# A change to a kernel

A Trainium2 kernel in raw Bass. Each change is traced through the code before it is run; then its result is given, and at the end why.

## The inputs

From the reference program:

~~~python
D_MODEL = 1024
BATCH = 1
SEQ = 256
DEPTH = 2
N_HEADS_ATTN = 8
HEAD_DIM = 64
N_KV_GROUPS = 2
HEADS_PER_GROUP = N_HEADS_ATTN // N_KV_GROUPS
D_ATTN = N_HEADS_ATTN * HEAD_DIM
D_KV = N_KV_GROUPS * HEAD_DIM
D_CONV = D_MODEL - D_ATTN
CONV_WIDTH = 3
CMP_BLOCK = 32
CMP_STRIDE = 16
CMP_OVERLAP = CMP_BLOCK // CMP_STRIDE
CMP_HIDDEN = 256
SEL_BLOCK = 64
SEL_RATIO = SEL_BLOCK // CMP_STRIDE
N_SELECT = 16
WINDOW = 512
Q_BLOCK = 128
ROPE_THETA = 500000.0
ROPE_DIM = HEAD_DIM // 4
D_FF = 2816
N_GATES = 3 * N_HEADS_ATTN
D_IN_PROJ = D_ATTN + 6 * D_KV + N_GATES + 3 * D_CONV
EPS = 1e-6
NEG_INF = -1e30
FORCE_SCORE = 1e9
MAX_POS_OFFSET = 1024
SCALE = 1.0 / math.sqrt(HEAD_DIM)
DEPTH_2 = 1
GRID_W = 64
CTX_LEN = 256
N_MOD = 6
F_GROUPS = 8
F_GROUP_DIM = 128
F_WIDTH = F_GROUPS * F_GROUP_DIM
D_INNER = 2 * D_MODEL
N_HEADS = D_INNER // HEAD_DIM
N_GROUPS = 4
HEADS_PER_GROUP_2 = N_HEADS // N_GROUPS
D_STATE = 128
BC_WIDTH = N_GROUPS * D_STATE
CONV_K = 5
CHUNK = 128
def setup_inputs(seed=0):
    out = dict(first_inputs(seed))
    for name, value in second_inputs(seed + 1).items():
        if name != "x":
            out[name + "_2"] = value
    return out
def setup_inputs(seed=0):
    import zlib
    import numpy as np
    out = dict(_drawn_inputs(seed))
    spreads = {}
    factors = {'cmp_pe_k': 8.0,
     'cmp_pe_v': 3.398,
     'ctx_2': 8.0,
     'c_ctx_2': 6.061,
     'b_mod_2': 3.707,
     'norm1_w_2': 7.136,
     'norm2_w_2': 3.548,
     'conv_b_2': 8.0,
     'd_skip_2': 64.0,
     'ssd_norm_w_2': 8.0,
     'b_router_2': 8.0,
     'b_gate_up_2': 8.0,
     'b_down_2': 42.027}
    for name, (base, spread) in spreads.items():
        noise = np.random.default_rng([zlib.crc32(name.encode()), seed]).standard_normal(out[name].shape)
        drawn = base * np.exp(spread * noise) if base else spread * noise
        out[name] = __import__('jax').numpy.asarray(drawn.astype(out[name].dtype))
    for name, factor in factors.items():
        out[name] = (out[name] * factor).astype(out[name].dtype)
    return out
~~~

## The kernel

This version passes the check below. Parts that the changes do not touch are left out, as marked.

~~~python
import numpy as np
import concourse.bass as bass
from concourse import mybir
F32 = mybir.dt.float32
F32R = mybir.dt.float32r
I32 = mybir.dt.int32
U32 = mybir.dt.uint32
ALU = mybir.AluOpType
ACT = mybir.ActivationFunctionType
AX = mybir.AxisListType
P = 128
SEQ = 256
MT = SEQ // P
D = 1024
KD = D // P
# ... lines 16 to 18 left out
CHUNK = 4096
RING = 3
HALF = CHUNK // 2
N_HI = 4
H, DK, G = 8, 64, 2
D_FF = 2816
N_GU = D_FF // 512
FF_TAIL = D_FF - 512 * N_GU
KF = D_FF // P
N_DOWN = -(-KF // 4)
# ... lines 29 to 32 left out
ROPE_HALF = 8
Z_COLS = 1304
assert FF_TAIL == 256 and KF == 22
# ... lines 36 to 38 left out
NH2, HD2, NG2, NSTATE = 32, 64, 4, 128
BC = NG2 * NSTATE
OFF_BF, OFF_BB, OFF_DT = 2048, 2560, 3072
# ... lines 42 to 47 stand in the diff
    "mixer_dve": "angle rotated dup u xb cmp_hidT cmp_vb cmp_s cmp_step cmp_sub cmp_p conv att_step mod_copied mod_added att_sum cmp_added u_scaled o_scaled",
    "mixer_pe": "cmp_turned cmp_kv cmp_scores cmp_p_turned cmp_o mod_turned xc_first bg_first",
    "mixer_act": "rope cmp_hid gates cmp_exp cmp_pT cmp_o_out kT kc2 qT",
    "second_dve": "mod_T tap cx_lo dt xw_c xw h1 h_decayed decay yo y_sum y z_mul AB_even uT_lo y_lo hx_lo g0 gated mix mix_lo o_gained",
# ... lines 52 to 57 left out
}.items() for name in names.split()}
# ... lines 59 to 67 left out
    def up(self, name, *key):
        step = 16 if name.startswith("dma_") else 1
        sem = self.sem(name)
        count = self.n[SHARED.get(name, name)] = self.n[SHARED.get(name, name)] + step
        if key:
            assert (name, key) not in self.marks, (name, key)
            self.marks[name, key] = count
        return sem, step
    def at(self, name, *key, back=0):
        sem, n = self.sem(name), self.known.get((name, key), 1)
        return sem, self.value(name, n, back)
# ... lines 79 to 99 left out
def view(t, off, *dims):
    n = int(np.prod(dims))
    a = t[:, off:off + n]
    if len(dims) == 1:
        return a
    names = "abcd"[:len(dims)]
    return a.rearrange(f"p ({' '.join(names)}) -> p {' '.join(names)}", **dict(zip(names, dims)))
# ... lines 107 to 129 left out
def constants_2():
# ... lines 131 to 138 left out
    c["slot"] = np.tile(i[None, :], (P, 1))
# ... lines 140 to 150 left out
    at, off = {}, 0
    for k, v in c.items():
        at[k] = (off, v.shape[1])
        off += v.shape[1]
    return at, np.concatenate([v.astype(np.float32) for v in c.values()], axis=1)
# ... lines 156 to 170 left out
class Half:
    def __init__(self, h, k, width, chunk, j):
        self.h, self.buf, self.k, self.width, self.chunk, self.j = h, h % N_HI, k, width, chunk, j
# ... lines 174 to 179 stand in the diff
        self.s = Signals(nc, known)
        self.stat = self.sb("stat", [P, 64])
        self.rope = self.sb("rope", [P, 2, MT, ROPE_HALF])
        ring_f, ring_r = self.both("ring", RING * CHUNK)
        self.ring = [ring_f[:, i * CHUNK:(i + 1) * CHUNK] for i in range(RING)]
        self.ring_lo = [ring_r[:, i * CHUNK:(i + 1) * CHUNK] for i in range(RING)]
        self.split_f, split_r = self.both("split", N_HI * HALF)
        self.split = [split_r[:, i * HALF:(i + 1) * HALF] for i in range(N_HI)]
        self.bank = [nc.alloc_psum_tensor(f"bank{i}", [P, 512], F32) for i in range(8)]
        self.x = self.sb("x", [P, MT, D])
        self.xf, self.xr = self.both("xT", 2 * KD * SEQ)
        self.xT = [view(self.xr, j * KD * SEQ, KD, SEQ) for j in range(2)]
# ... lines 192 to 194 left out
        self.cols = self.sb("cols", [P, D])
# ... lines 196 to 206 left out
        at = self.nc.sbuf_base
# ... lines 208 to 213 left out
    def plan_stream(self):
        t = self.t
        self.chunks, self.halves, self.in_slot, self.used, self.n_slots = [], [], [None] * RING, {}, RING
        n_ffn = 2 * N_GU + 1 + N_DOWN
        for layer in range(DEPTH):
            for part in range(3):
                if part == 1:
                    self.plan_mixer(t["stream1"][layer, n_ffn:n_ffn + 10], t["stream2"][6 * layer:6 * layer + 6])
                    continue
                at = 0 if part == 0 else n_ffn + 10
                for c in range(2 * N_GU + 1):
                    self.add_chunk(t["stream1"][layer, at + c], KD, 512, True)
                for c in range(N_DOWN):
                    n = min(4, KF - 4 * c)
# ... lines 228 to 238 stand in the diff
            self.add_chunk(t["stream2"][c], 4, D, True)
        self.raw = [chunk for chunk in self.chunks if not chunk.halves]
        self.pe_raw = self.pe_half = self.act_half = self.dve_half = 0
    def plan_mixer(self, own, mod):
        for c, w in enumerate((512, 512, Z_COLS - 1024, 512, 512)):
            self.add_chunk(own[c, :, 0:KD * w], KD, w, True)
        for c in range(2):
            self.add_chunk(own[6 + c], 16, CMP_HIDDEN, False)
        self.add_chunk(own[5], KD, 512, True)
        for c in range(6):
            self.add_chunk(mod[c], KD, 512, False)
            if c == 3:
                u_part = self.add_chunk(own[9], 4, D, True)
                self.used[u_part.c] = u_part.c + 2.5
        self.add_chunk(own[8], 4, D, True)
    def add_chunk(self, src, kt, width, split, by_column=False):
        slot = min(range(self.n_slots), key=lambda i: self.used[self.in_slot[i].c] if self.in_slot[i] else i - RING)
        chunk = self.in_slot[slot] = Chunk(len(self.chunks), src, kt, width, slot, self.in_slot[slot])
        self.used[chunk.c] = chunk.c
        self.chunks.append(chunk)
        if split:
            n = 2 if kt * width > HALF else 1
            for j in range(n):
                half = Half(len(self.halves), kt if by_column else kt // n, width // n if by_column else width, chunk, j)
                chunk.halves.append(half)
                self.halves.append(half)
        return chunk
    def sp_stream(self):
        sp, up = self.nc.sync, self.s.up
# ... lines 268 to 276 stand in the diff
                n = half.k * half.width
                if half.h:
                    sp.dma_start(self.ring[ch.slot][:, half.j * HALF:half.j * HALF + n],
                                 ch.src[:, half.j * n:(half.j + 1) * n]).then_inc(*up(f"dma_ring{ch.slot}_{half.j}", ch.c))
    def free_at(self, chunk, j):
        return self.s.at("half_used", chunk.halves[min(j, len(chunk.halves) - 1)].h) if chunk.halves else self.raw_at(chunk.c)
    def raw_at(self, c):
        return self.s.at("raw_used", c)
    def raw_up(self, c):
        return self.s.up("raw_used", c)
    def part(self, half, ring):
        return ring[half.chunk.slot][:, half.j * HALF:half.j * HALF + half.k * half.width]
    def act_split(self, n=1):
        act, at, up = self.nc.scalar, self.s.at, self.s.up
        for half in self.halves[self.act_half:self.act_half + n]:
            if half.h == 0:
                act.wait_ge(*at("dma_first_half", 0))
            else:
                act.wait_ge(*at(f"dma_ring{half.chunk.slot}_{half.j}", half.chunk.c))
            if half.h >= N_HI:
                act.wait_ge(*at("half_used", half.h - N_HI))
            hi = self.split[half.buf][:, 0:half.k * half.width]
            act.copy(hi, self.part(half, self.ring)).then_inc(*up("half_hi", half.h))
# ... lines 300 to 311 stand in the diff
        if wait:
            self.pe_wait_half(half)
# ... lines 314 to 326 stand in the diff
        return mm
    def pe_wide(self, actT, banks, freed, turned=None):
        pe, at, up = self.nc.tensor, self.s.at, self.s.up
        k0 = 0
        while k0 < KD:
            half, w = self.pe_take()
            for m in range(MT):
# ... lines 334 to 337 left out
                for k in range(half.k):
                    mm = self.matmul3(self.bank[banks[m]][:, 0:half.width], actT,
                                      (slice(None), k0 + k, slice(m * P, (m + 1) * P)), w, (slice(None), k),
# ... lines 341 to 345 left out
        pe, at, up = self.nc.tensor, self.s.at, self.s.up
# ... lines 347 to 367 left out
    def pe_deep(self, actT, kt, part_ready, st, between, inside=None):
        pe, at, up = self.nc.tensor, self.s.at, self.s.up
# ... lines 370 to 385 left out
        self.mm = self.matmul3(self.bank[2 * m + h][:, :], actT, (slice(None), k_at, slice(m * P, (m + 1) * P)),
                               w, (slice(None), k, slice(h * 512, (h + 1) * 512)), k_at == k_first, k_at == k_last)
    def pe_last(self, actT, k0, st, part_ready, inside=None):
        pe, at, up = self.nc.tensor, self.s.at, self.s.up
        parts = [self.pe_take(wait=False) for j in range(2)]
        a, b = self.tiles
        if self.next is None:
# ... lines 393 to 395 left out
        for i, (j, k, m) in enumerate(order):
# ... lines 397 to 400 left out
                pe.wait_ge(*at(*part_ready(m, k0 + 2 * j + k)))
            for h in range(2):
                self.pe_deep_part(actT, k0 + 2 * j + k, None, m, h, w, k, k0 + 3)
# ... lines 404 to 410 stand in the diff
            elif j not in [o[0] for o in order[i + 1:]]:
                mm.then_inc(*up("half_used", half.h))
        return "half_used", half.h
    def act_rstd(self, st, src, width, col):
        act, at, up = self.nc.scalar, self.s.at, self.s.up
        for m in range(MT):
            if m:
                act.wait_ge(*at("sum_sq", st, m - 1))
            act.activation(self.squares[:, 0:width], src[:, m, :], ACT.Square, scale=width ** -0.5,
                           accum_out=self.stat[:, col + m:col + m + 1]).then_inc(*up("sum_sq", st, m))
    def pool_rstd(self, st, col):
        pool, at, up = self.nc.gpsimd, self.s.at, self.s.up
        s = self.stat[:, col:col + MT]
        pool.wait_ge(*at("sum_sq", st, MT - 1))
        pool.tensor_scalar(s, s, EPS, None, ALU.add).then_inc(*up("mean_sq", st))
        pool.wait_ge(*at("mean_sq", st))
        pool.tensor_tensor(s, s, self.stat[:, 62:62 + MT], ALU.pow).then_inc(*up("rstd", st))
    def pool_rstd_of(self, st, col, m):
        pool, at, up = self.nc.gpsimd, self.s.at, self.s.up
# ... lines 430 to 435 left out
        act, at, up = self.nc.scalar, self.s.at, self.s.up
# ... lines 437 to 440 left out
        dve, at, up = self.nc.vector, self.s.at, self.s.up
# ... lines 442 to 444 left out
    def pe_turn(self, st, src, kt, waits):
        pe, at, up = self.nc.tensor, self.s.at, self.s.up
# ... lines 447 to 458 left out
        act, at, up = self.nc.scalar, self.s.at, self.s.up
# ... lines 460 to 470 left out
    def dve_turn_lo(self, st, gain, dst, kt):
        dve, at, up = self.nc.vector, self.s.at, self.s.up
        for q in range(kt // 2):
            b = 4 + q % 4
            dve.wait_ge(*at("turn_hi", st, q))
            if gain is None:
                both = self.bank[b][:, :].rearrange("p (k n) -> p k n", k=2)
                dve.tensor_tensor(dst[1][:, 2 * q:2 * q + 2, :], both, dst[0][:, 2 * q:2 * q + 2, :].bitcast(F32),
                                  ALU.subtract).then_inc(*up("turn_lo", st, q))
# ... lines 480 to 486 left out
        pe, at, up = self.nc.tensor, self.s.at, self.s.up
# ... lines 488 to 493 left out
        act, at, up = self.nc.scalar, self.s.at, self.s.up
# ... lines 495 to 499 left out
    def dve_turn_x(self, st, gain, m, h):
        dve, at, up = self.nc.vector, self.s.at, self.s.up
        dve.wait_ge(*at("turn_hi", st, m, h))
        for k in range(4):
            to = (slice(None), 4 * h + k, slice(m * P, (m + 1) * P))
# ... lines 505 to 509 left out
        act, at, up = self.nc.scalar, self.s.at, self.s.up
# ... lines 511 to 522 left out
        pool, at, up = self.nc.gpsimd, self.s.at, self.s.up
# ... lines 524 to 529 left out
    def dve_joint(self, st):
        dve, at, up = self.nc.vector, self.s.at, self.s.up
        dve.wait_ge(*at("dma_row", st))
        for m in self.tiles:
            for h in range(2):
                cols = slice(h * 512, (h + 1) * 512)
                dve.wait_ge(*at("post_sq", st, m, h))
                dve.tensor_tensor(self.hout[:, m, cols], self.bank[2 * m + h][:, :], self.row[:, cols],
                                  ALU.mult).then_inc(*up("hout", st, m, h))
            dve.wait_ge(*at("post_rstd", st, m))
            for h in range(2):
                cols = slice(h * 512, (h + 1) * 512)
                dve.wait_ge(*at("hout", st, m, h))
# ... lines 543 to 553 left out
        self.hout = view(self.work, off + 4096, MT, D)
# ... lines 555 to 561 left out
        at = self.layer * N_LAYER_COLS + LAYER_COLS[name][0]
        return self.cols[:, at:at + 8]
    def pool_ffn(self, st, before, post_row):
        if before:
            self.nc.gpsimd.wait_ge(*self.s.at("x_new", before, self.tiles_in[1], 1))
# ... lines 567 to 572 left out
        pe, at, up = self.nc.tensor, self.s.at, self.s.up
# ... lines 574 to 609 left out
    def act_ffn(self, st):
        act, at, up = self.nc.scalar, self.s.at, self.s.up
# ... lines 612 to 628 left out
        for i in range(N_GU + 1):
            width = 512 if i < N_GU else FF_TAIL
# ... lines 631 to 642 left out
            self.act_split(1 if i < N_GU else 2)
            if i == 1 and not self.before:
# ... lines 645 to 652 left out
                self.act_scaled("ctx", self.ctx, self.ctx, 2)
        hidden_hi(N_GU, FF_TAIL)
        if self.last_ffn:
# ... lines 656 to 662 stand in the diff
    def dve_ffn(self, st):
        dve, at, up = self.nc.vector, self.s.at, self.s.up
        if not self.before:
            self.dve_split(1)
            dve.wait_ge(*at("dma_first", 0))
            dve.wait_ge(*at("dma_cols", 0))
            for h in range(2):
                if h:
                    self.dve_split(1)
                for m in range(MT):
                    self.dve_turn_x(st, self.gain, m, h)
        self.dve_split(2)
        if not self.before:
            self.dve_rope()
        def hidden_lo(i, width):
            for j2 in range(0, width // P, 2):
# ... lines 679 to 681 left out
                dve.tensor_tensor(lo, self.bank[6 + q % 2][:, :].rearrange("p (a b) -> p a b", a=2), hi.bitcast(F32),
                                  ALU.subtract).then_inc(*up("hT_lo", st, q))
        for i in range(N_GU + 1):
            width = 512 if i < N_GU else FF_TAIL
# ... lines 686 to 690 left out
            for m in range(MT):
                up_part = (self.bank[self.up_banks(i)[m]][:, :] if i < N_GU
                           else self.bank[self.gate_banks(i)[m]][:, width:2 * width])
                dve.wait_ge(*at("silu", st, i, m))
                dve.scalar_tensor_tensor(self.hid[i % 2][:, m, 0:width], up_part, self.stat[:, m:m + 1],
                                         self.sig[i % 2][:, m, 0:width], ALU.mult, ALU.mult).then_inc(*up("hid", st, i, m))
            if i:
                hidden_lo(i - 1, 512)
            self.dve_split(1 if i < N_GU else 2)
# ... lines 700 to 702 left out
                self.dve_scaled("ctx", self.ctx, self.ctx, 2)
        hidden_lo(N_GU, FF_TAIL)
        if self.last_ffn:
# ... lines 706 to 713 stand in the diff
    def ffn(self, st, before, pre, post_row, following):
        self.ffn_views()
        self.st, self.last_ffn = st, following is None
        self.before, self.gain, self.next = before, self.gain_of(pre), following
        self.tiles_in, self.tiles = (1, 0) if before and before[0] == "m" else (0, 1), (0, 1)
        self.gate_done, self.up_done = [None] * (N_GU + 1), [None] * (N_GU + 1)
        self.pool_ffn(st, before, post_row)
# ... lines 721 to 724 left out
        act, at, up = self.nc.scalar, self.s.at, self.s.up
# ... lines 726 to 737 left out
        dve, at, up, last = self.nc.vector, self.s.at, self.s.up, self.s.last
# ... lines 739 to 769 left out
    def dve_rotate(self, dst, src, m, nh, tmp, key):
        dve, up, last = self.nc.vector, self.s.up, self.s.last
        cos, sin = (spread(self.rope[:, i, m, :], 1, nh) for i in range(2))
        x1, x2 = src[:, :, 0:ROPE_HALF], src[:, :, ROPE_HALF:2 * ROPE_HALF]
# ... lines 774 to 777 left out
        dve.tensor_tensor(dst[:, :, 0:ROPE_HALF], t[0], t[1], ALU.subtract).then_inc(*up("rotated"))
# ... lines 779 to 781 left out
        at = [0]
# ... lines 783 to 805 left out
        at[0] = scratch
# ... lines 807 to 809 left out
        self.hout = view(self.work, 1024, MT, D)
# ... lines 811 to 815 left out
    def pool_mixer(self, st, before, post_row, conv_row):
        pool, at, up = self.nc.gpsimd, self.s.at, self.s.up
        pool.wait_ge(*at("x_new", before, 1, 1))
# ... lines 819 to 839 left out
        for i, src in enumerate(srcs):
# ... lines 841 to 844 left out
        pe, at, up, bank = self.nc.tensor, self.s.at, self.s.up, self.bank
# ... lines 846 to 862 left out
        pe, at, up, bank = self.nc.tensor, self.s.at, self.s.up, self.bank
        b, m, g = self.units[i]
        pe.wait_ge(*at("p", st, i))
        for half in range(2):
# ... lines 867 to 876 left out
        pe, at, up = self.nc.tensor, self.s.at, self.s.up
# ... lines 878 to 889 left out
        pe, at, up, bank, ident = self.nc.tensor, self.s.at, self.s.up, self.bank, self.ident
# ... lines 891 to 944 left out
        pe, at, up = self.nc.tensor, self.s.at, self.s.up
# ... lines 946 to 948 left out
        for j, (half, w) in enumerate(self.bg_parts):
# ... lines 950 to 958 left out
        pe, up = self.nc.tensor, self.s.up
# ... lines 960 to 966 left out
        pe, at = self.nc.tensor, self.s.at
# ... lines 968 to 972 left out
        pe, at, up = self.nc.tensor, self.s.at, self.s.up
# ... lines 974 to 982 left out
        pe, at, up = self.nc.tensor, self.s.at, self.s.up
        pe.wait_ge(*at("p", st, 7))
        pe.wait_ge(*at("turn_lo", (st, "u"), 1))
        half, w = self.pe_take()
# ... lines 987 to 994 left out
    def pe_compress(self, st):
        pe, at, up, bank = self.nc.tensor, self.s.at, self.s.up, self.bank
        pe.wait_ge(*at("xb", st))
        pe.wait_ge(*at("kc2", st, 0))
        chunks = [self.pe_take_raw() for kv in range(2)]
        for j in range(16):
            for kv in range(2):
                ch, w = chunks[kv]
                mm = pe.matmul(bank[6][32 * kv:32 * kv + 32, 0:CMP_HIDDEN],
                               self.xb[kv][:, j].rearrange("p a b -> p (a b)"), w[:, j, :], start=(j == 0), stop=(j == 15))
                if j == 15:
                    mm.then_inc(*self.raw_up(ch.c))
        self.cmp_chunk = [ch.c for ch, w in chunks]
    def pe_compressed_turn(self, st):
        pe, at, up = self.nc.tensor, self.s.at, self.s.up
# ... lines 1010 to 1016 left out
        pe, at, up, bank = self.nc.tensor, self.s.at, self.s.up, self.bank
# ... lines 1018 to 1027 left out
        pe, at, up, bank = self.nc.tensor, self.s.at, self.s.up, self.bank
# ... lines 1029 to 1039 left out
        pe, at, up = self.nc.tensor, self.s.at, self.s.up
# ... lines 1041 to 1047 left out
        pe, at, up = self.nc.tensor, self.s.at, self.s.up
# ... lines 1049 to 1052 left out
    def pe_mod(self, st, n):
        pe, at, up, bank = self.nc.tensor, self.s.at, self.s.up, self.bank
        c = self.mod_at + n
        ch, w = self.pe_take_raw()
# ... lines 1057 to 1065 left out
        mm.then_inc(*self.raw_up(ch.c))
        self.mod_chunk[c] = ch.c
    def pe_mod_turn(self, st, n):
        pe, at, up, bank = self.nc.tensor, self.s.at, self.s.up, self.bank
# ... lines 1070 to 1073 left out
        elif n in (3, 4):
# ... lines 1075 to 1079 left out
    def dve_mod(self, n):
        dve, at, up = self.nc.vector, self.s.at, self.s.up
        c = self.mod_at + n
        dve.wait_ge(*self.raw_at(self.mod_chunk[c]))
# ... lines 1084 to 1087 left out
        dve, at, up = self.nc.vector, self.s.at, self.s.up
# ... lines 1089 to 1095 left out
        act, at, up = self.nc.scalar, self.s.at, self.s.up
# ... lines 1097 to 1109 left out
        act, up = self.nc.scalar, self.s.up
# ... lines 1111 to 1113 left out
        act, at = self.nc.scalar, self.s.at
# ... lines 1115 to 1120 left out
        act, at, up = self.nc.scalar, self.s.at, self.s.up
# ... lines 1122 to 1125 left out
    def act_mixer(self, st):
        act, at, up, bank = self.nc.scalar, self.s.at, self.s.up, self.bank
# ... lines 1128 to 1154 left out
        act.wait_ge(*self.raw_at(self.cmp_chunk[0]))
        act.wait_ge(*self.raw_at(self.cmp_chunk[1]))
# ... lines 1157 to 1194 left out
        act, at, up = self.nc.scalar, self.s.at, self.s.up
# ... lines 1196 to 1200 left out
        act, at, up = self.nc.scalar, self.s.at, self.s.up
# ... lines 1202 to 1207 left out
    def dve_turn_o(self, st, m):
        dve, at, up = self.nc.vector, self.s.at, self.s.up
        dve.wait_ge(*at("turn_hi", (st, "o"), m))
        for k in range(4):
            to = (slice(None), k, slice(m * P, (m + 1) * P))
# ... lines 1213 to 1216 left out
        dve, at, up = self.nc.vector, self.s.at, self.s.up
# ... lines 1218 to 1221 left out
        act, at, up = self.nc.scalar, self.s.at, self.s.up
# ... lines 1223 to 1231 left out
        dve, at, up = self.nc.vector, self.s.at, self.s.up
# ... lines 1233 to 1241 left out
        dve, at, up = self.nc.vector, self.s.at, self.s.up
# ... lines 1243 to 1251 left out
        dve, at, up, last = self.nc.vector, self.s.at, self.s.up, self.s.last
# ... lines 1253 to 1270 left out
        dve, at, up = self.nc.vector, self.s.at, self.s.up
# ... lines 1272 to 1279 left out
        dve, at, up, last, bank = self.nc.vector, self.s.at, self.s.up, self.s.last, self.bank
# ... lines 1281 to 1371 left out
        dve, at, up = self.nc.vector, self.s.at, self.s.up
# ... lines 1373 to 1378 left out
        dve, at, up = self.nc.vector, self.s.at, self.s.up
# ... lines 1380 to 1383 left out
    def dve_compressed_scores(self, st):
        dve, at, up, last, att = self.nc.vector, self.s.at, self.s.up, self.s.last, self.att
# ... lines 1386 to 1398 left out
        dve.tensor_tensor(s3, s3, smax.unsqueeze(2).broadcast_to([P, 16, NCP]), ALU.subtract).then_inc(*up("cmp_sub", st))
    def dve_compressed_p(self, st):
        dve, at, up, last, att = self.nc.vector, self.s.at, self.s.up, self.s.last, self.att
# ... lines 1402 to 1417 left out
        pool, at, up, last = self.nc.gpsimd, self.s.at, self.s.up, self.s.last
# ... lines 1419 to 1429 left out
        dve, at, up = self.nc.vector, self.s.at, self.s.up
# ... lines 1431 to 1435 left out
        self.before, self.next = before, following
# ... lines 1437 to 1443 left out
    def second_views(self):
        def w(off, *dims):
            return view(self.work, off, *dims)
        def wr(off, *dims):
            return view(self.work_r, off, *dims)
# ... lines 1449 to 1453 left out
        at = -(-(1024 + n2 + N_COLS_2) // 32) * 32
# ... lines 1455 to 1458 left out
        self.g1, self.g2 = self.row, self.cols
        self.ctx = w(20480, MT, D)
# ... lines 1461 to 1476 stand in the diff
        self.y = w(18432, MT, D_INNER)
        self.yo, self.cbT = w(22528, 512), [w(23040 + i * P, P) for i in range(2)]
        self.dec = [w(11264 + i * 512, 4, P) for i in range(2)]
        self.B = w(0, 2, BC)
        self.BT = [view(self.xf, d * 2048, NG2, SEQ) for d in range(2)]
        self.CT = [view(self.xf, d * 2048 + 1024, NG2, SEQ) for d in range(2)]
# ... lines 1483 to 1510 left out
        pool, up, t = self.nc.gpsimd, self.s.up, self.t
# ... lines 1512 to 1516 left out
        act, at, up = self.nc.scalar, self.s.at, self.s.up
# ... lines 1518 to 1521 left out
        for src, dst in ((self.ident, self.ident_r), (self.con["neg_f"], self.neg_r[0]), (self.con["neg_b"], self.neg_r[1])):
# ... lines 1523 to 1578 left out
    def dve_context_lo(self):
        dve, at, up = self.nc.vector, self.s.at, self.s.up
        dve.wait_ge(*at("cx_hi", 0))
        dve.wait_ge(*self.raw_at(self.dt_chunk[0]))
        dve.tensor_tensor(self.cx[1], self.src[0], self.cx[0].bitcast(F32), ALU.subtract).then_inc(*up("cx_lo", 0))
# ... lines 1584 to 1590 stand in the diff
        return self.s.at("half_used", self.conv_half[n]) if n % 2 else self.s.at("conv_mm", n)
    def pe_conv(self, n):
        pe, at, up = self.nc.tensor, self.s.at, self.s.up
        if n % 2 == 0:
# ... lines 1595 to 1604 stand in the diff
            pe.wait_ge(*at("hx_lo" if n else "cx_lo", 0))
        x, cols = self.conv_src(n), slice(n % 2 * P, (n % 2 + 1) * P)
        for k in range(KD):
            for i, (y, z) in enumerate(((0, 0), (0, 1), (1, 0))):
# ... lines 1609 to 1613 left out
    def pe_conv_turn(self, n):
# ... lines 1615 to 1617 left out
        before = [i for i in range(n) if i % 2 == n % 2 and self.conv_turns(i)]
        pe.wait_ge(*(at("turn_out", before[-1]) if before else at("hout", self.before, 1, n)))
# ... lines 1620 to 1631 left out
    def act_conv(self, n):
        act, at, up = self.nc.scalar, self.s.at, self.s.up
        kind, a, j, block = self.blocks[n]
        act.wait_ge(*at("tap", n))
# ... lines 1636 to 1651 left out
    def dve_conv(self, n):
# ... lines 1653 to 1656 left out
        for tap in (0, 1, 3, 4):
            s = tap - 2
            to = acc[:, max(0, -s):SEQ - max(0, s)]
            if tap:
                dve.wait_ge(*last("tap"))
            dve.scalar_tensor_tensor(to, src[:, max(0, s):SEQ - max(0, -s)], wt[:, tap:tap + 1], to, ALU.mult,
# ... lines 1663 to 1675 stand in the diff
        pe.wait_ge(*at("dt", "dA", s))
        for t in range(MT):
            for d, tri in ((0, self.con["tri_f"]), (1, self.con["tri_b"])):
                c0 = (2 * t + d) * NH2
                pe.matmul(bank[5][:, c0:c0 + NH2], tri, dA[:, t, d, :], start=True, stop=True)
        pe.matmul(bank[5][:, 128:256], self.con["ones"], flat(dA), start=True, stop=True).then_inc(*up("cumsum", s))
    def act_softplus(self, s):
        act, at, up, last = self.nc.scalar, self.s.at, self.s.up, self.s.last
        tmp = self.tmp2
        act.wait_ge(*at("dt", "raw", s))
        act.activation(tmp, flat(self.T[s]["dt"]), ACT.Abs).then_inc(*up("softplus"))
        act.wait_ge(*last("softplus"))
        act.activation(tmp, tmp, ACT.Exp, scale=-1.0).then_inc(*up("softplus"))
        if s == 0:
            act.activation(self.a_neg, self.col2["a_log"], ACT.Exp).then_inc(*up("softplus"))
        act.wait_ge(*last("softplus"))
        act.activation(tmp, tmp, ACT.Ln, bias=1.0).then_inc(*up("softplus", s))
    def act_dt(self, s):
        act, at, up = self.nc.scalar, self.s.at, self.s.up
        T = self.T[s]
        act.wait_ge(*at("dt", "ends", s))
        if s:
            act.activation(flat(T["nb"]), flat(T["nb"]), ACT.Ln).then_inc(*up("d_exp"))
            act.activation(flat(T["d_in"]), flat(T["acs"]), ACT.Exp).then_inc(*up("d_exp"))
            act.activation(flat(T["d_all"]), flat(T["d_all"]), ACT.Exp).then_inc(*up("d_exp"))
        act.activation(flat(T["dX"]), flat(T["dX"]), ACT.Exp).then_inc(*up("d_exp", s))
    def dve_dt_raw(self, s):
        dve, up = self.nc.vector, self.s.up
        dve.wait_ge(*self.raw_at(self.dt_chunk[s]))
        dve.tensor_tensor(self.T[s]["dt"].rearrange("p t d h -> p t (d h)"),
                          self.bank[5][:, 256:384].rearrange("p (t n) -> p t n", t=MT),
                          spread(self.col2["dt_bias"], 1, MT), ALU.add).then_inc(*up("dt", "raw", s))
    def dve_dt_step(self, s):
        dve, at, up, last = self.nc.vector, self.s.at, self.s.up, self.s.last
        T = self.T[s]
        dtf = flat(T["dt"])
        dve.wait_ge(*at("softplus", s))
        dve.tensor_scalar(dtf, dtf, 0.0, None, ALU.max).then_inc(*up("dt"))
        dve.wait_ge(*last("dt"))
        dve.tensor_tensor(dtf, dtf, self.tmp2, ALU.add).then_inc(*up("dt"))
        dve.wait_ge(*last("dt"))
        dve.scalar_tensor_tensor(T["dA"].rearrange("p t d h -> p t (d h)"), T["dt"].rearrange("p t d h -> p t (d h)"),
                                 -1.0, spread(self.a_neg, 1, MT), ALU.mult, ALU.mult).then_inc(*up("dt", "dA", s))
    def dve_dt_ends(self, s):
        dve, at, up, last = self.nc.vector, self.s.at, self.s.up, self.s.last
        T, total = self.T[s], self.bank[5][:, 128:256].rearrange("p (t d h) -> p t d h", t=MT, d=2)
        dve.wait_ge(*at("cumsum", s))
        dve.tensor_copy(flat(T["acs"]), self.bank[5][:, 0:128]).then_inc(*up("dt"))
        if s:
            dve.tensor_copy(flat(T["d_all"]), self.bank[5][:, 128:256]).then_inc(*up("dt"))
            dve.tensor_scalar(flat(T["nb"]), flat(T["dt"]), 1e-30, None, ALU.max).then_inc(*up("dt"))
        dve.wait_ge(*last("dt"))
        dve.tensor_tensor(T["dX"], total, T["acs"], ALU.subtract).then_inc(*(up("dt", "ends", s) if s else up("dt")))
        if s == 0:
            dve.wait_ge(*last("dt"))
            for d, t in ((0, 0), (1, 1)):
                i = dve.tensor_tensor(T["dX"][:, t, d], T["dX"][:, t, d], total[:, 1 - t, d], ALU.add)
            i.then_inc(*up("dt", "ends", s))
    def dve_dt_last(self, s):
        dve, at, up = self.nc.vector, self.s.at, self.s.up
        T = self.T[s]
        dve.wait_ge(*at("d_exp", s))
        if s:
            dve.tensor_tensor(flat(T["nb"]), flat(T["nb"]), flat(T["acs"]), ALU.subtract).then_inc(*up("dt", "nb"))
        dve.tensor_tensor(flat(T["dX"]), flat(T["dX"]), flat(T["dt"]), ALU.mult).then_inc(*up("dt", "dX", s))
# ... lines 1741 to 1744 left out
    def pe_state_ctx(self, g):
        pe, at, up = self.nc.tensor, self.s.at, self.s.up
        if g == 0:
            pe.wait_ge(*at("turn_even", "x1", 5))
            pe.wait_ge(*at("turn_odd", "x1", 7))
        pe.wait_ge(*at("xw_c", g))
        for d in range(2):
            if g:
                pe.wait_ge(*at("h0", d, g - 1))
            for t in range(MT):
                mm = pe.matmul(self.bank[6 + d][:, :], self.Bc[d][:, t, g * P:(g + 1) * P], self.xw_c[d][t],
                               start=(t == 0), stop=(t == MT - 1))
            mm.then_inc(*up("state_c", d, g))
    def act_state_ctx(self, g):
        act, at, up = self.nc.scalar, self.s.at, self.s.up
        for d in range(2):
            act.wait_ge(*at("state_c", d, g))
            act.copy(self.h_st[d][:, g * 512:(g + 1) * 512], self.bank[6 + d][:, :]).then_inc(*up("h0", d, g))
# ... lines 1763 to 1773 left out
    def x_after(self, m):
        return ("x_new", self.before, m, 1)
    def pe_projections(self):
        pe, at = self.nc.tensor, self.s.at
        for n in range(56):
            if n == 12:
                pe.wait_ge(*at("turn_even", "x1", 5))
# ... lines 1781 to 1800 stand in the diff
                self.act_conv_turn(n - 3)
            if n % 2 == 0:
                self.act_split(1)
            if n == 1:
                for m in range(MT):
                    act.wait_ge(*at(*self.x_after(m)))
                    act.wait_ge(*self.s.last("post_sq" if m == 0 else "sum_sq"))
                    act.activation(self.squares[:, 0:D], self.x[:, m, :], ACT.Square, scale=D ** -0.5,
                                   accum_out=self.stat[:, 4 + m:5 + m]).then_inc(*up("sum_sq", "x1", m))
            elif n == 3:
# ... lines 1811 to 1822 stand in the diff
        self.act_conv_turn(54)
        self.act_conv_turn(55)
# ... lines 1825 to 1841 stand in the diff
                self.dve_turn_odd("x1", self.gain1[:, 0], self.mod_T[:, 0, :, 0], self.src[1])
            if n in (14, 18, 22, 26):
                self.dve_xw_ctx((n - 14) // 4)
            elif n == 15:
                dve.wait_ge(*at("hx_hi", 0))
                dve.wait_ge(*self.raw_at(self.dt_chunk[1]))
# ... lines 1848 to 1854 stand in the diff
            pool.wait_ge(*at("turn_out", 43 + 4 * g))
            skip = self.col2["d_skip"][:, 8 * g:8 * g + 8].unsqueeze(2).broadcast_to([P, 8, HD2])
            for m in range(MT):
                cols = slice(g * 512, (g + 1) * 512)
                pool.tensor_tensor(self.heads8(self.y[:, m, cols]), self.heads8(self.X[:, m, cols]), skip,
                                   ALU.mult).then_inc(*up("y_skip", m, g))
    def pe_piece(self, p):
# ... lines 1862 to 1868 left out
        if j == 0:
            pe.wait_ge(*(at("z_out", c - 1, m) if c else at("tap", 54 + m)))
# ... lines 1871 to 1993 left out
    def pe_dense(self):
# ... lines 1995 to 2010 left out
        for i, part in enumerate((2, 5)):
            for h in range(2):
# ... lines 2013 to 2016 left out
                mm.then_inc(*up("g_spread", part, h))
# ... lines 2018 to 2090 left out
    def act_dense(self):
# ... lines 2092 to 2107 left out
        for i, (part, dst) in enumerate(((2, self.g1), (5, self.g2))):
            for h in range(2):
                act.wait_ge(*at("g_spread", part, h))
                act.copy(dst[:, h * 512:(h + 1) * 512], bank[4 + 2 * i + h][:, :]).then_inc(*up("g_out", part, h))
# ... lines 2112 to 2136 left out
    def dve_dense(self):
# ... lines 2138 to 2149 left out
        for g in range(8):
            dve.wait_ge(*at("uT_hi", g))
            dve.tensor_tensor(self.uT[1][:, g, :], bank[4 + g % 4][:, 0:SEQ], self.uT[0][:, g, :].bitcast(F32),
                              ALU.subtract).then_inc(*up("uT_lo", g))
# ... lines 2154 to 2181 left out
        def turned_lo(m, h):
            dve.wait_ge(*at("mix_hi", m, h))
            to = (slice(None), slice(4 * h, 4 * h + 4), slice(m * P, (m + 1) * P))
            dve.tensor_tensor(self.mixT[1][to], bank[4 + 2 * m + h][:, :].rearrange("p (k n) -> p k n", k=4),
                              self.mixT[0][to].bitcast(F32), ALU.subtract).then_inc(*up("mix_lo", m, h))
# ... lines 2187 to 2437 left out
    def sp_expert(self, first, key):
        sp, t = self.nc.sync, self.t
        at, up = self.s.at, self.s.up
        for q in range(6):
            if key == "next":
                sp.wait_ge(*at(f"w_used{q}", 0))
            sp.dma_start(self.slots[q], t["stream3"][first + q]).then_inc(*up(f"dma_w{q}", key))
# ... lines 2445 to 2486 left out
    def pe_pair(self, q, bank, lhsT, k0, start, stop):
        self.nc.tensor.wait_ge(*self.s.at(f"dma_w{q}", "next", back=1))
# ... lines 2489 to 2494 left out
    def pe_expert(self):
        pe, at, up, bank = self.nc.tensor, self.s.at, self.s.up, self.bank
        pe.wait_ge(*at("xg_left", "next", back=1))
        pe.wait_ge(*at("xg_right", "next", back=1))
        for part in range(2):
            for c in range(2):
                self.pe_pair(2 * part + c, part, lambda k: self.xg[:, k, :], 4 * c, c == 0, False)
            if part == 0:
                pe.wait_ge(*at("PW", "next", back=1))
# ... lines 2504 to 2506 left out
            mm.then_inc(*up("gate_up", part))
# ... lines 2508 to 2517 left out
        pe.wait_ge(*at("Pm", "next"))
# ... lines 2519 to 2577 left out
    def sp_first_expert(self):
        sp, at, up = self.nc.sync, self.s.at, self.s.up
        for q in (2, 5, 0, 1, 3, 4):
            if q < RING:
                sp.wait_ge(*self.free_at(self.in_slot[q], 1))
            if q == 2:
                sp.wait_ge(*at("half_used", self.first_piece + 19))
            elif q == 5:
                sp.wait_ge(*at("mix_turned", 1, 1))
            elif q >= RING:
                sp.wait_ge(*at("half_used", max(half.h for half in self.halves if half.buf // 2 == q - RING)))
            sp.dma_start(self.slots[q], self.t["stream3"][q]).then_inc(*up(f"dma_w{q}", "first"))
    def experts(self):
# ... lines 2591 to 2594 left out
        before = dict(s.n)
# ... lines 2596 to 2654 left out
    def sp_end(self):
        sp, at, up, t = self.nc.sync, self.s.at, self.s.up, self.t
        for m in range(MT):
            for h in range(2):
                cols = slice(h * 512, (h + 1) * 512)
                sp.wait_ge(*at("final", m, h))
                sp.dma_start(t["out"][m * P:(m + 1) * P, cols], self.end[:, m, cols]).then_inc(*up("dma_out", m, h))
        sp.wait_ge(*at("dma_out", MT - 1, 1))
    def begin(self):
        sp, pool, act, dve, pe = self.nc.sync, self.nc.gpsimd, self.nc.scalar, self.nc.vector, self.nc.tensor
        at, up, t = self.s.at, self.s.up, self.t
        pos_i = view(self.work, WORK - 256, MT).bitcast(I32)
        sp.dma_start(self.ring[0][:, 0:HALF], self.chunks[0].src[:, 0:HALF]).then_inc(*up("dma_first_half", 0))
        sp.dma_start(self.consts, t["consts1"]).then_inc(*up("dma_first"))
        sp.dma_start(self.x[:, :, :], t["x"].rearrange("(m p) d -> p m d", p=P)).then_inc(*up("dma_first", 0))
# ... lines 2670 to 2677 left out
    def build(self):
# ... lines 2679 to 2686 left out
        before = [None, *stages]
# ... lines 2688 to 2831 left out
~~~

## The check

Each version is built for the chip and then run in the instruction-level simulator with its race detector on. The run must end, and the outputs must be finite and agree with the reference within bounds. A version can fail by a data race, a semaphore race, a deadlock, NaN or inf, wrong values, a read of memory that it has not written, or a refusal by the build. The simulator fills memory that was never written with NaN and refuses most reads of bytes that still belong to an earlier tile.

## Change 1, to the kernel above

~~~diff
--- before.py
+++ after.py
@@ -42,6 +42,7 @@
 OFF_CF, OFF_CB, OFF_Z, OFF_F, OFF_GF, OFF_GS = 3136, 3648, 4160, 6208, 7232, 8256
 N_EXP, TOP_K = 32, 4
 N_MOD = 6
+FIRST_BY_DVE, POOL_HALVES = 2, 21
 SLOTS = 64
 ROUNDS = SEQ // SLOTS
 SHARED = {name: sem for sem, names in {
@@ -174,6 +175,7 @@
 class Chunk:
     def __init__(self, c, src, kt, width, slot, before):
         self.c, self.src, self.kt, self.width, self.slot, self.before, self.halves = c, src, kt, width, slot, before, []
+        self.j0 = 0
 class Kernel:
     def __init__(self, nc, t, known):
         self.nc, self.t = nc, t
@@ -228,11 +230,15 @@
                     self.add_chunk(t["stream1"][layer, at + 2 * N_GU + 1 + c, :, 0:n * D], n, D, True)
         n_mod = N_MOD * D // 512
         x_c, dt_c, bf_c, cf_c, bb_c, cb_c = [n_mod + c for c in range(4)], *(n_mod + c for c in range(4, 9))
-        for i, c in enumerate((dt_c, bf_c, bb_c, x_c[0], dt_c, *x_c[1:], bf_c, cf_c, bb_c, cb_c, *x_c)):
-            w = 2 * NH2 if c == dt_c else 512
-            self.add_chunk(t["stream2"][c, :, 0:KD * w], KD, w, c != dt_c, c != dt_c)
-            self.n_slots = RING - 1
+        last_2 = self.in_slot[2].before if len(self.in_slot[2].halves) == 1 else self.in_slot[2]
+        steps = Chunk(len(self.chunks), t["stream2"][dt_c, :, 0:KD * 2 * NH2], KD, 2 * NH2, 2, last_2)
+        steps.j0 = 1
+        self.chunks.append(steps)
+        self.n_slots = RING - 1
+        for c in (bf_c, bb_c, *x_c, bf_c, cf_c, bb_c, cb_c, *x_c):
+            self.add_chunk(t["stream2"][c], KD, 512, True, True)
         self.first_piece = len(self.halves)
+        self.pool_half = self.pool_first = self.first_piece - 28 + FIRST_BY_DVE
         for c in range(n_mod + 9, n_mod + 19):
             self.add_chunk(t["stream2"][c], KD, 512, True)
         for c in (n_mod + 23, n_mod + 24, *range(n_mod + 19, n_mod + 23), n_mod + 25, n_mod + 26):
@@ -268,9 +274,11 @@
         for ch in self.chunks:
             for j in range(0 if ch.halves else -(-ch.kt * ch.width // HALF)):
                 if ch.before:
-                    sp.wait_ge(*self.free_at(ch.before, j))
+                    sp.wait_ge(*self.free_at(ch.before, ch.j0 + j))
                 cols = slice(j * HALF, min((j + 1) * HALF, ch.kt * ch.width))
-                sp.dma_start(self.ring[ch.slot][:, cols], ch.src[:, cols]).then_inc(*up(f"dma_ring{ch.slot}_{j}", ch.c))
+                to = slice(ch.j0 * HALF + cols.start, ch.j0 * HALF + cols.stop)
+                sp.dma_start(self.ring[ch.slot][:, to], ch.src[:, cols]).then_inc(
+                    *up(f"dma_ring{ch.slot}_{ch.j0 + j}", ch.c))
             for half in ch.halves:
                 if ch.before:
                     sp.wait_ge(*self.free_at(ch.before, half.j))
@@ -300,12 +308,22 @@
             self.act_half += 1
     def dve_split(self, n=1):
         dve, at, up = self.nc.vector, self.s.at, self.s.up
+        if self.dve_half == self.pool_first:
+            self.dve_half += POOL_HALVES
         for half in self.halves[self.dve_half:self.dve_half + n]:
             hi = self.split[half.buf][:, 0:half.k * half.width]
             dve.wait_ge(*at("half_hi", half.h))
             dve.tensor_tensor(self.part(half, self.ring_lo), self.part(half, self.ring), hi.bitcast(F32),
                               ALU.subtract).then_inc(*up("half_lo", half.h))
             self.dve_half += 1
+    def pool_split(self):
+        pool, at, up = self.nc.gpsimd, self.s.at, self.s.up
+        half = self.halves[self.pool_half]
+        pool.wait_ge(*at("half_hi", half.h))
+        pool.tensor_tensor(self.part(half, self.ring_lo), self.part(half, self.ring),
+                           self.split[half.buf][:, 0:half.k * half.width].bitcast(F32),
+                           ALU.subtract).then_inc(*up("half_lo_pool", half.h))
+        self.pool_half += 1
     def pe_take(self, wait=True):
         half = self.halves[self.pe_half]
         self.pe_half += 1
@@ -314,13 +332,14 @@
         hi = self.split[half.buf][:, 0:half.k * half.width]
         return half, [v.rearrange("p (k n) -> p k n", k=half.k) for v in (hi, self.part(half, self.ring_lo))]
     def pe_wait_half(self, half):
-        self.nc.tensor.wait_ge(*self.s.at("half_lo", half.h))
+        by_pool = self.pool_first <= half.h < self.pool_first + POOL_HALVES
+        self.nc.tensor.wait_ge(*self.s.at("half_lo_pool" if by_pool else "half_lo", half.h))
     def pe_take_raw(self):
         chunk = self.raw[self.pe_raw]
         self.pe_raw += 1
         for j in range(-(-chunk.kt * chunk.width // HALF)):
-            self.nc.tensor.wait_ge(*self.s.at(f"dma_ring{chunk.slot}_{j}", chunk.c))
-        return chunk, self.ring[chunk.slot][:, 0:chunk.kt * chunk.width].rearrange("p (k n) -> p k n", k=chunk.kt)
+            self.nc.tensor.wait_ge(*self.s.at(f"dma_ring{chunk.slot}_{chunk.j0 + j}", chunk.c))
+        return chunk, view(self.ring[chunk.slot], chunk.j0 * HALF, chunk.kt, chunk.width)
     def matmul3(self, out, a, a_at, w, w_at, start, stop):
         for n, (x, y) in enumerate(((0, 0), (0, 1), (1, 0))):
             mm = self.nc.tensor.matmul(out, a[x][a_at], w[y][w_at], start=start and n == 0, stop=stop and n == 2)
@@ -404,7 +423,7 @@
                 mm = self.mm
                 if m == b and j and self.next and h == 0:
                     self.pe_turn_x(self.next[0], a, k)
-            if inside and i == (1 if self.next else 3):
+            if inside and i == (1 if self.next else 0):
                 inside()
             if (j, m) not in [(o[0], o[2]) for o in order[i + 1:]] and j and m == a:
                 mm.then_inc(*up("first_tile", st))
@@ -656,7 +675,9 @@
             self.act_split(3)
             self.act_context_turned()
             self.act_context_hi()
-            self.act_split(KF // 2 - 5)
+            self.act_split(KF // 2 - 6)
+            self.act_softplus(0)
+            self.act_split(1)
         else:
             self.act_split(KF // 2 - 2)
         self.act_joint(st, self.down_done, 0.5)
@@ -706,8 +727,11 @@
             self.dve_split(3)
             self.dve_context_turned()
             self.dve_split(KF // 2 - 7)
+            self.dve_dt_raw(0)
             self.dve_context_lo()
-            self.dve_split(2)
+            self.dve_split(1)
+            self.dve_dt_step(0)
+            self.dve_split(1)
         else:
             self.dve_split(KF // 2 - 2)
         self.dve_joint(st)
@@ -1461,16 +1485,15 @@
         self.src = [w(14336, KD, SEQ), view(self.ring[2], 0, KD, SEQ)]
         self.cx = [wr(16384, KD, SEQ), wr(14336, KD, SEQ)]
         self.hx = [view(self.ring_lo[2], HALF, KD, SEQ), view(self.ring_lo[2], 0, KD, SEQ)]
-        self.dt_chunk = {}
         self.h_st = [w(3072 + d * D_INNER, D_INNER) for d in range(2)]
         self.X = w(7168, MT, D_INNER)
         self.xw_c = [[w(7168 + (2 * d + t) * 512, 512) for t in range(MT)] for d in range(2)]
         self.x1s = w(9216, MT, D)
         self.acc = [w(11264 + i * SEQ, SEQ) for i in range(3)]
         self.T = [{k: w(12032 + 128 * i, MT, 2, NH2) for i, k in enumerate(("dt", "dA", "acs", "dX"))},
-                  {k: w(12544 + 128 * i, MT, 2, NH2)
+                  {k: w(12736 + 128 * i, MT, 2, NH2)
                    for i, k in enumerate(("dt", "dA", "acs", "dX", "d_in", "d_all", "nb"))}]
-        self.a_neg, self.tmp2 = w(13440, 2 * NH2), w(13504, 128)
+        self.a_neg, self.tmp2 = w(12544, 2 * NH2), w(12608, 128)
         self.xw = w(13632, 512)
         self.Xc = [w(18432 + i * D, MT, 512) for i in range(2)]
         self.Bc = [w(20480 + d * D, MT, BC) for d in range(2)]
@@ -1584,7 +1607,7 @@
     def conv_src(self, n):
         return self.cx if n < 24 else self.hx
     def conv_bank(self, n):
-        return self.bank[(0, 1, 4)[n % 3]]
+        return self.bank[(4, 6, 7)[n] if n < 3 else (0, 1, 4)[n % 3]]
     def conv_turns(self, n):
         return self.blocks[n][0] != "C"
     def conv_at(self, n):
@@ -1595,10 +1618,10 @@
             self.conv_now = self.pe_take()
         half, w = self.conv_now
         self.conv_half[n] = half.h
-        if n >= 2:
-            pe.wait_ge(*(at("tap", n - 3) if n >= 3 else at("cx_lo", 0)))
-        else:
-            pe.wait_ge(*at("hout", self.before, 0, n))
+        if n >= 5:
+            pe.wait_ge(*at("tap", n - 3))
+        elif n >= 3:
+            pe.wait_ge(*at("hout", self.before, 0, n - 3))
         if n == 8:
             pe.wait_ge(*at("turn_even", "x1", 1))
         elif n in (0, 24):
@@ -1663,13 +1686,15 @@
                                      ALU.add).then_inc(*(up("tap", n) if tap == 4 else up("tap")))
     def pe_dt(self, s):
         pe = self.nc.tensor
-        ch, w = self.pe_take_raw()
-        self.dt_chunk[s] = ch.c
+        if s == 0:
+            ch, self.dt_weights = self.pe_take_raw()
+            self.dt_chunk = [ch.c, "steps of x1"]
+        w = self.dt_weights
         for t in range(MT):
             for k in range(KD):
                 mm = pe.matmul(self.bank[5][:, 256 + t * 64:256 + (t + 1) * 64], self.src[s][:, k, t * P:(t + 1) * P], w[:, k, :],
                                start=(k == 0), stop=(k == KD - 1))
-        mm.then_inc(*self.raw_up(ch.c))
+        mm.then_inc(*self.raw_up(self.dt_chunk[s]))
     def pe_cumsum(self, s):
         pe, at, up, bank = self.nc.tensor, self.s.at, self.s.up, self.bank
         dA = self.T[s]["dA"]
@@ -1781,20 +1806,20 @@
                 pe.wait_ge(*at("turn_odd", "x1", 7))
                 self.pe_dt(1)
             self.pe_conv(n)
-            if n in (1, 25):
+            if n in (0, 27):
                 self.pe_cumsum(n // 24)
             if n == 7:
                 self.pe_turn_whole("x1", self.x1s, [("scaled0", "x1"), ("scaled1", "x1"), ("dt", "ends", 0)])
-            if n in (16, 20, 24, 28):
-                self.pe_state_ctx((n - 16) // 4)
+            if n in (17, 21, 25, 29):
+                self.pe_state_ctx((n - 17) // 4)
         self.pe_conv_turn(54)
         self.pe_conv_turn(55)
     def act_projections(self):
         act, at, up = self.nc.scalar, self.s.at, self.s.up
         for n in range(56):
-            if n in (0, 24):
-                self.act_softplus(n // 24)
             self.act_conv_first(n)
+            if n == 1:
+                self.act_dt(0)
             if n:
                 self.act_conv(n - 1)
             if n >= 3 and self.conv_turns(n - 3):
@@ -1811,12 +1836,15 @@
                 self.act_scaled("x1", self.x, self.x1s, 4)
             elif n == 7:
                 self.act_turn_even("x1", self.gain1[:, 0], self.mod_T[:, 0, :, 0], self.src[1])
-            elif n in (2, 26):
-                self.act_dt(n // 24)
-            elif n in (16, 20, 24, 28):
-                self.act_state_ctx((n - 16) // 4)
-            elif n == 13:
+            elif n == 24:
+                self.act_softplus(1)
+            elif n == 29:
+                self.act_dt(1)
+            if n in (18, 22, 26, 30):
+                self.act_state_ctx((n - 18) // 4)
+            if n == 13:
                 act.wait_ge(*at("turn_odd", "x1", 7))
+                act.wait_ge(*self.raw_at(self.dt_chunk[1]))
                 act.copy(self.hx[0], self.src[1]).then_inc(*up("hx_hi", 0))
         self.act_conv(55)
         self.act_conv_turn(53)
@@ -1825,17 +1853,21 @@
     def dve_projections(self):
         dve, at, up = self.nc.vector, self.s.at, self.s.up
         for n in range(56):
-            if n in (0, 24):
-                self.dve_dt_raw(n // 24)
             self.dve_conv(n)
-            if n % 2 == 0:
+            if n >= 2 * POOL_HALVES and n % 2 == 0:
                 self.dve_split(1)
-            if n in (0, 24):
-                self.dve_dt_step(n // 24)
-            elif n in (2, 26):
-                self.dve_dt_ends(n // 24)
-            elif n in (3, 27):
-                self.dve_dt_last(n // 24)
+            if n == 0:
+                self.dve_dt_ends(0)
+            elif n == 2:
+                self.dve_dt_last(0)
+            elif n == 23:
+                self.dve_dt_raw(1)
+            elif n == 25:
+                self.dve_dt_step(1)
+            elif n == 28:
+                self.dve_dt_ends(1)
+            elif n == 30:
+                self.dve_dt_last(1)
             if n == 3:
                 self.dve_scaled("x1", self.x, self.x1s, 4)
             elif n == 7:
@@ -1848,7 +1880,10 @@
                 dve.tensor_tensor(self.hx[1], self.src[1], self.hx[0].bitcast(F32), ALU.subtract).then_inc(*up("hx_lo", 0))
     def pool_projections(self):
         pool, at, up = self.nc.gpsimd, self.s.at, self.s.up
-        self.pool_rstd("x1", 4)
+        for i in range(POOL_HALVES):
+            self.pool_split()
+            if i == 1:
+                self.pool_rstd("x1", 4)
         pool.wait_ge(*at("h0", 0, 3))
         pool.wait_ge(*at("h0", 1, 3))
         for g in range(NG2):
~~~

### Trace

1. Hunks in the diff's order.
 - Constants 2 and 21; `Chunk.j0`.
 - `plan_stream`: one step-weight chunk in ring slot 2, upper half, replaces two; the 14 conv chunks keep their order; `pool_first` is set.
 - `sp_stream`, `pe_take_raw`: offset `j0`, semaphore `dma_ring2_1`.
 - `dve_split`, `pool_split`, `pe_wait_half`: 21 halves move to GpSimd, new semaphore `half_lo_pool`.
 - `pe_last`: `inside` runs at i=0 instead of 3.
 - `act_ffn`, `dve_ffn`: `dt_raw(0)`, softplus(0) and `dt_step(0)` move into the last FFN.
 - `second_views`: `a_neg` at 12544, `tmp2` at 12608, `T[1]` at 12736.
 - Conv banks for n<3: 4, 6, 7, with new waits.
 - `pe_dt` keeps its weights for s=1.
 - The projection loops of PE, ACT, DVE and GpSimd are rescheduled.

2. Which slot-2 chunk precedes the steps? Each FFN has 11+6=17 chunks, each mixer 16. Layer 0: FFN c=0..16, mixer 17..32, FFN 33..49. `u_part` c=29 is in slot 2 with used 31.5; c=30, 31, 32 go to slots 0, 1, 0, then c=33 to 1 and c=34 to 2. Layer 1 repeats this: `u_part` c=79 in slot 2, c=83 in slot 1, so FFN chunk c uses slot (c-82)%3. The last chunk, c=99, is in slot 2; it has `kt=2`, 2*1024=HALF, one half. `last_2` is therefore its `before`, c=96.

3. Can the steps DMA wait on something inside `pe_last`, now that `inside` runs at i=0? `free_at(ch.before, ch.j0 + j)` is c=96's half 1. Down chunks start at c=94, so that is down half 5 of 0..10, while `pe_last` takes halves 9 and 10. It is released earlier; no cycle. Chunk 99 fills only columns 0..2047 and the steps fill 2048..2559, so they do not overlap.

4. Step bytes and names. `view(ring[2], 2048, 8, 64)` covers exactly the 512 loaded columns. PE waits on `dma_ring2_1` with key c=100, whose earlier increment (c=96) was consumed before this DMA was issued, so there is no shared count in flight. The weights must live until `pe_dt(1)` at n=12. `src[1]` is columns 0..2047. `hx[0]` overlays the weights, but ACT at n=13 now has `act.wait_ge(*self.raw_at(self.dt_chunk[1]))`, which closes this. `used` has no entry for c=100, but later picks look only at slots 0 and 1.

5. Split counts. ACT in the last FFN: formerly 3+6=9, now 3+5+1=9. DVE: 3+4+2, now 3+4+1+1. Formerly DVE then did 28 splits at n=0,2..54. Now it does n=42..54, 7 splits, and skips 21: 7+21=28. Half 23 fell at n=42 before (with two ahead) and does so now. The starting lead of two rests partly on lines left out; the constant `FIRST_BY_DVE` and the one-half-per-even-n cadence agree with it.

6. Is the GpSimd split ordered and legal? It waits `half_hi`, which ACT raises after the DMA wait; operands are SBUF only. PE waits `half_lo_pool` for halves 2..22. ACT reuses a split buffer only after `half_used`, and SP refills after `half_used`. Each lo semaphore has one incrementing engine. The Trainium skill lists GpSimd elementwise work as slower, not illegal; on a 32-bit rounded output dtype there it does not say.

7. Does GpSimd block `rstd`? It splits halves 2 and 3, then waits `sum_sq` of x1. ACT makes hi for half 2 at n=0 and half 3 at n=2, and sums at n=1; `act_scaled` comes at n=3, after both. Half 4 at n=4 needs `half_used` of conv half 0, released by n=1. The last, half 22, is at ACT n=40; `h0` of g=3 comes at n=30. No cycle.

8. The FFN exchange. DVE after 7 splits waits for `pe_dt(0)`; by the two-half lead those 7 finish the FFN's halves, so PE can reach i=0. ACT makes 8 splits before `act_softplus(0)`, which waits `dt raw`. DVE then does `context_lo` (hi raised earlier), split conv half 0 (ACT's eighth), `dt_step` (softplus), split conv half 1 (ACT's ninth). Conv half 1's buffer waits for down half 8, used before `pe_last`. No cycle. `dve_context_lo` already read `dt_chunk[0]`, so PE code was emitted before DVE code, and removing the dictionary is safe.

9. Do `T[0]`, `a_neg` and `tmp2` (12032..12735) hit live FFN data? The FFN layout's `off` is left out. `hout` at off+4096 cannot meet `cx` (14336..18431), which outlives it; off=14336 fits, and hT of 2*22*256=11264 columns then ends at 14336 if it starts at 3072. In that reading the lo part starts at 8704 and the new data lies in k=13..15, while `pe_last` reads k=18..21 (13312 on). Its old `a_neg` place, 13440, would have hit k=18. `pe_dt(0)` completes after the earlier in-order matmuls, and the first new write waits for it. No printed line contradicts this.
 Sums: 12544+64=12608, +128=12736, +7*128=13632=`xw`. Exact.

10. Column constants `dt_bias` and `a_log` are now read earlier. The wait for their load is left out. Formerly only `dve_joint` stood between the context code and `dve_dt_raw(0)`, and its printed waits name the row, sums and rstd, so the load's order appears to be set earlier. Unproved. Waits inside the `inside` callback for `src[0]` and bank 5 are also left out.

11. Conv banks. n=0 waits `cx_lo`, which follows DVE's context reads and, through `cx_hi`, ACT's; n=1 and 2 (banks 6, 7) issue after it. n=3 and 4 use banks 0 and 1 and wait `hout` m=0, h=0 and 1, whose readers ended. n=5 returns to bank 4 with `tap(2)`, later than `tap(0)`. n=6 waits `tap(3)`. `pe_turn_whole` follows conv 7, which waited `tap(4)`, covering banks 6 and 7; `("dt","ends",0)` still covers bank 5.

12. Second step table. PE writes bank 5 at n=12; DVE reads at n=23; ACT softplus n=24; DVE step n=25; PE cumsum n=27 (27//24=1); DVE ends n=28; ACT n=29; DVE last n=30. Each wait points at an earlier trip or an already issuable conv: PE conv 27 needs `tap(24)`. For s=0: PE cumsum after conv 0, DVE ends n=0, ACT n=1, DVE n=2. No cycle.

13. Context states: `xw_c` at DVE 14, 18, 22, 26; PE at 17, 21, 25, 29; ACT at 18, 22, 26, 30. PE g=1 at n=21 needs ACT's n=18 copy. DVE n=18 follows PE n=17 even if it waits for `state_c`. Banks 6 and 7 are free by then. Closed.

14. No fault follows from the printed lines. The riskiest new access is the FFN-time write of `T[0]["dt"]` over work columns; `dve.wait_ge(*self.raw_at(self.dt_chunk[s]))` orders it after every matmul through i=0 of `pe_last`. What remains open is the constant load and the layout left out. The forecast is a pass.

Verdict before the run: it passes the check (chance of passing: 77 in 100).

### Result

The version passed the check.

## Why change 1 passed

A near version read memory that it had not written, or went out of bounds:

~~~text
RuntimeError: Attempt to read data for sbuf tensor split (id: 10) accessed memory that's potentially conflicting with
  - split_r_50 (line 212, 
~~~

From that version to this one:

~~~diff
--- before.py
+++ after.py
@@ -322,5 +322,5 @@
         pool.wait_ge(*at("half_hi", half.h))
         pool.tensor_tensor(self.part(half, self.ring_lo), self.part(half, self.ring),
-                           self.split_f[:, half.buf * HALF:(half.buf + 1) * HALF],
+                           self.split[half.buf][:, 0:half.k * half.width].bitcast(F32),
                            ALU.subtract).then_inc(*up("half_lo_pool", half.h))
         self.pool_half += 1
@@ -1883,5 +1883,5 @@
         for i in range(POOL_HALVES):
             self.pool_split()
-            if i == 2:
+            if i == 1:
                 self.pool_rstd("x1", 4)
         pool.wait_ge(*at("h0", 0, 3))
~~~

The moved subtraction could most easily have broken where GpSimd reads the high part. `split` has two names, `self.split_f, split_r = self.both("split", N_HI * HALF)`, and `self.split` is cut from `split_r`. ScalarE fills it through that name: `hi = self.split[half.buf][:, 0:half.k * half.width]`. The passing `pool_split` reads `self.split[half.buf][:, 0:half.k * half.width].bitcast(F32)`, the form that `dve_split` uses.

The near version read `self.split_f[:, half.buf * HALF:(half.buf + 1) * HALF]`. Its message names a read of `split` that conflicts with `split_r_50`, which fits that line. The other hunk runs `pool_rstd` one split earlier and touches no read of `split`, so it does not bear on this message; with `i == 2`, `rstd` would come after half 4, whose high part ScalarE makes at n=4, after `act_scaled` at n=3, which is a wait cycle if `act_scaled`, whose body is left out, waits for `rstd`. The length is not the difference: a conv half holds 8*256 = 2048 columns, which is HALF. The rule comes from the check and the message: the checker refuses most reads through one tensor of bytes that belong to another, this one among them, and `pool.wait_ge(*at("half_hi", half.h))` does not lift it. It is bookkeeping over names, and the near version on a chip is not run.

The handover also holds: PE waits on `half_lo_pool` for exactly the 21 halves, 2 to 22, that GpSimd takes.

The trace in hindsight. The forecast was right. Steps 5 to 7 decided it: counts of 7+21 = 28, the semaphore chosen by half, and the order of GpSimd's splits against `rstd`. A clause of the trace is false: step 10 says that only `dve_joint` stood between the context code and `dve_dt_raw(0)`, but `self.dve_split(2)` stood there too; its only wait is `half_hi`, so the step's conclusion is unchanged. Step 6 closed the new operand with "operands are SBUF only" and the `half_hi` wait; it did not set `self.split` against `split_f`, which is the point the near version failed on. Step 9 guessed the FFN layout, and step 10 left the load of `dt_bias` and `a_log` open; steps 8 and 13 lean on bodies left out. The pass shows that none of these, nor the float32r output on GpSimd, is a fault in the simulator; it does not confirm the guessed layout.

To carry over. When a subtraction moves to another engine and its input has two tensor names over the same bytes, check that the new read goes through the name under which the bytes were written, bitcast if needed, as well as behind the right wait.
